# A change to a kernel

A Trainium2 kernel in Tile for eight cores. Each change is traced through the code before it is run; then its result is given, and at the end why.

## The inputs

From the reference program:

~~~python
D_MODEL = 1024
BATCH = 1
SEQ = 2048
DEPTH = 1
HEAD_DIM = D_MODEL // 16
ATTN_HEADS = 6
ATTN_WIDTH = ATTN_HEADS * HEAD_DIM
ATTN_PATTERNS = ((128, 1), (512, 4), (2048, 16))
HEADS_PER_PATTERN = ATTN_HEADS // len(ATTN_PATTERNS)
CONV_GROUPS = 4
CONV_WIDTH = CONV_GROUPS * HEAD_DIM
CONV_TAPS = 31
LRU_HEADS = 6
LRU_WIDTH = LRU_HEADS * HEAD_DIM
LRU_CONV_TAPS = 4
LRU_C = 8.0
MIX_WIDTH = ATTN_WIDTH + CONV_WIDTH + LRU_WIDTH
D_FF = 4 * D_MODEL
RMS_EPS = 1e-6
LN_EPS = 1e-5
Q0 = 0
K0 = Q0 + ATTN_WIDTH
V0 = K0 + ATTN_WIDTH
CA0 = V0 + ATTN_WIDTH
CG0 = CA0 + CONV_WIDTH
LG0 = CG0 + CONV_WIDTH
LX0 = LG0 + LRU_WIDTH
IN_COLS = LX0 + LRU_WIDTH
kernel_name = "hymba_style_conv_dilattn_rglru_block"
_drawn_inputs = setup_float32
def setup_float32(seed: int = 0) -> dict:
    key = jax.random.key(0)
    ks = jax.random.split(key, 20)
    n = jax.random.normal
    f32 = jnp.float32
    x = n(ks[0], (BATCH, SEQ, D_MODEL), f32)
    norm1_g = 1.0 + 0.02 * n(ks[1], (DEPTH, D_MODEL), f32)
    w_in = n(ks[2], (DEPTH, D_MODEL, IN_COLS), f32) * D_MODEL ** -0.5
    conv_dw_w = n(ks[3], (DEPTH, CONV_TAPS, CONV_WIDTH), f32) * CONV_TAPS ** -0.5
    conv_dw_b = 0.02 * n(ks[4], (DEPTH, CONV_WIDTH), f32)
    conv_ln_g = 1.0 + 0.02 * n(ks[5], (DEPTH, CONV_WIDTH), f32)
    conv_ln_b = 0.02 * n(ks[6], (DEPTH, CONV_WIDTH), f32)
    lru_conv_w = n(ks[7], (DEPTH, LRU_CONV_TAPS, LRU_WIDTH), f32) * LRU_CONV_TAPS ** -0.5
    lru_conv_b = 0.02 * n(ks[8], (DEPTH, LRU_WIDTH), f32)
    blk = LRU_WIDTH // LRU_HEADS
    lru_wa = n(ks[9], (DEPTH, LRU_HEADS, blk, blk), f32) * blk ** -0.5
    lru_ba = 0.02 * n(ks[10], (DEPTH, LRU_WIDTH), f32)
    lru_wx = n(ks[11], (DEPTH, LRU_HEADS, blk, blk), f32) * blk ** -0.5
    lru_bx = 0.02 * n(ks[12], (DEPTH, LRU_WIDTH), f32)
    a_c = jax.random.uniform(ks[13], (DEPTH, LRU_WIDTH), f32, 0.9, 0.999)
    a0 = a_c ** (1.0 / LRU_C)
    lru_lambda = jnp.log(a0) - jnp.log1p(-a0)
    w_out = n(ks[14], (DEPTH, MIX_WIDTH, D_MODEL), f32) * MIX_WIDTH ** -0.5
    norm2_g = 1.0 + 0.02 * n(ks[15], (DEPTH, D_MODEL), f32)
    w_up = n(ks[16], (DEPTH, D_MODEL, D_FF), f32) * D_MODEL ** -0.5
    w_down = n(ks[17], (DEPTH, D_FF, D_MODEL), f32) * D_FF ** -0.5
    final_g = 1.0 + 0.02 * n(ks[18], (D_MODEL,), f32)
    return {"x": x, "norm1_g": norm1_g, "w_in": w_in, "conv_dw_w": conv_dw_w, "conv_dw_b": conv_dw_b,
            "conv_ln_g": conv_ln_g, "conv_ln_b": conv_ln_b, "lru_conv_w": lru_conv_w, "lru_conv_b": lru_conv_b,
            "lru_wa": lru_wa, "lru_ba": lru_ba, "lru_wx": lru_wx, "lru_bx": lru_bx, "lru_lambda": lru_lambda,
            "w_out": w_out, "norm2_g": norm2_g, "w_up": w_up, "w_down": w_down, "final_g": final_g}
def setup_float32(seed=0):
    import zlib
    import numpy as np
    out = dict(_drawn_inputs(seed))
    spreads = {}
    factors = {'norm1_g': 5.126,
     'conv_dw_b': 31.836,
     'conv_ln_g': 59.464,
     'conv_ln_b': 64.0,
     'lru_ba': 21.866,
     'lru_bx': 43.41,
     'norm2_g': 10.456,
     'final_g': 25.334,
     'lru_conv_b': 5.156}
    for name, (base, spread) in spreads.items():
        noise = np.random.default_rng([zlib.crc32(name.encode()), seed]).standard_normal(out[name].shape)
        drawn = base * np.exp(spread * noise) if base else spread * noise
        out[name] = __import__('jax').numpy.asarray(drawn.astype(out[name].dtype))
    for name, factor in factors.items():
        out[name] = (out[name] * factor).astype(out[name].dtype)
    return out
def setup_inputs():
    return {k: jnp.asarray(v).astype(jnp.bfloat16) for k, v in setup_float32(0).items()}
~~~

## The kernel

This version passes the check below.

~~~python
import numpy as np
import ml_dtypes
import concourse.bass as bass
import concourse.tile as tile
from concourse import mybir
from concourse.dve_ops import TENSOR_TENSOR_REDUCE_ADD_MIN
from concourse.libnrt import PhysicalAddress, get_dma_mask_from_physical, logical_to_physical_core_id
from concourse.kernels.custom_comms.mesh import (
    tile_mesh_allgather_device,
    tile_mesh_alltoall_device,
)
BF = mybir.dt.bfloat16
F32 = mybir.dt.float32
ACT = mybir.ActivationFunctionType
ALU = mybir.AluOpType
AX = mybir.AxisListType
GROUPS = [list(range(8))]
BIG = 1.0e30
D = 1024
def input_shard_spec():
    return {}
def _tables():
    p = np.arange(128)
    ident = np.eye(128, dtype=np.float32)
    nat = (p % 16) * 8 + p // 16
    perm = np.zeros((128, 128), np.float32)
    perm[p, nat] = 1.0
    def neg(dist, ok):
        return np.where(ok, -dist, -BIG).astype(np.float32)
    kk = np.arange(256)
    d1 = nat[:, None] + 128 - kk[None, :]
    t1 = np.zeros((2, 128, 2, 256), np.float32)
    for later in range(2):
        for a in range(2):
            t1[later, :, a] = neg(d1, (d1 >= 0) & (d1 <= 128) & ((kk >= 128) | (later + a > 0)))
    base = lambda a: 256 * (p % 8) + 128 * a + 8 * (p // 8)
    own = 8 * np.arange(256)
    t3 = np.zeros((128, 2, 256), np.float32)
    t2 = np.zeros((2, 128, 2, 512), np.float32)
    for a in range(2):
        dt = base(a)[:, None] - own[None, :]
        t3[:, a] = neg(dt // 16, (dt >= 0) & (dt % 16 == 0))
        for half in range(2):
            shift = 4 if half == 0 else -4
            d = np.concatenate([dt, dt - shift], axis=1)
            t2[half, :, a] = neg(d // 4, (d >= 0) & (d <= 512))
    flags = np.zeros((8, 128, 10), np.float32)
    for c in range(8):
        flags[c, :, 0] = -BIG if c == 0 else 0.0
        flags[c, :, 1] = 0.0 if c == 0 else 1.0
        if c > 0:
            flags[c, :, 2 + c - 1] = 1.0
    slopes = 2.0 ** (-8.0 * np.arange(1, 7) / 6)
    s = [float(slopes[h] * (1, 4, 16)[h // 2]) for h in range(6)]
    qs = np.zeros((128, 3), np.float32)
    for h in range(6):
        qs[(h % 2) * 64 : (h % 2) * 64 + 64, h // 2] = 0.125 / s[h]
    return ident, perm, t1, t2, t3, flags, s, qs
def kernel(tc, ins, outs):
    nc = tc.nc
    out = outs[0]
    bf = lambda a: np.ascontiguousarray(a).astype(ml_dtypes.bfloat16)
    ident_n, perm_n, t1_n, t2_n, t3_n, flags_n, slope, qs_n = _tables()
    i_ident = nc.inline_tensor(bf(ident_n), "c_ident")
    packed = np.concatenate(
        [perm_n, t3_n.reshape(128, 512)], axis=1
    )
    i_pack = nc.inline_tensor(bf(packed), "c_pack")
    i_id32 = nc.inline_tensor(bf(np.tile(np.eye(32, dtype=np.float32), (4, 1))), "c_idsmall")
    i_t1 = nc.inline_tensor(bf(t1_n), "c_tone")
    i_t2 = nc.inline_tensor(bf(t2_n), "c_ttwo")
    flags_n = np.concatenate([flags_n, np.broadcast_to(qs_n, (8, 128, 3))], axis=2)
    i_flags = nc.inline_tensor(np.ascontiguousarray(flags_n), "c_flags")
    x = ins["x"][0]
    w_in = ins["w_in"][0].rearrange("(k p) c -> p k c", p=128)
    w_out = ins["w_out"][0].rearrange("(k p) c -> p k c", p=128)
    w_up = ins["w_up"][0].rearrange("(k p) f -> p k f", p=128)
    w_down = ins["w_down"][0].rearrange("(f p) d -> p f d", p=128)
    pid = nc.sync.partition_id()
    from contextlib import ExitStack
    es = ExitStack()
    with es:
        P = lambda name, bufs=1, **k: es.enter_context(tc.tile_pool(name=name, bufs=bufs, **k))
        cp = P("const")
        wp = P("weights", 6)
        keep = P("keep")
        sm_ = P("small", 4)
        mes = ExitStack()
        es.callback(mes.close)
        M = lambda name, bufs=1, **k: mes.enter_context(tc.tile_pool(name=name, bufs=bufs, **k))
        xp = M("xraw", 5)
        wk = M("work", 2)
        big = M("big")
        pp = P("psum", 1, space=bass.MemoryType.PSUM)
        BANKS = {"z": 4, "S": 2}
        def bank(dtype=F32, tag="z"):
            return pp.tile([128, 512 if dtype == F32 else 1024], dtype, name=f"bank_{tag}", tag=tag, bufs=BANKS[tag])
        turned = pp.tile([128, 2, 512], BF, name="turned")
        summed = pp.tile([128, 4, 128], F32, name="summed")
        ident = cp.tile([128, 128], BF, name="ident")
        rows1 = cp.tile([11, 128], BF, name="rows1")
        nc.scalar.dma_start(rows1[0:8, :], ins["norm1_g"][0].rearrange("(a b) -> a b", b=128))
        nc.scalar.dma_start(rows1[8:11, :], ins["lru_lambda"][0].rearrange("(a b) -> a b", b=128))
        nc.scalar.dma_start(ident[:], i_ident[:])
        rows2 = cp.tile([76, 128], BF, name="rows2")
        nc.gpsimd.memset(rows2[:], 0.0)
        nc.gpsimd.dma_start(rows2[0:62, :], ins["conv_dw_w"][0].rearrange("k (t b) -> (k t) b", b=128))
        nc.gpsimd.dma_start(rows2[64:76, :], ins["lru_conv_w"][0].rearrange("k (t b) -> (k t) b", b=128))
        id32 = cp.tile([128, 32], BF, name="id32")
        nc.gpsimd.dma_start(id32[:], i_id32[:])
        xs_view = x.rearrange("(a p r) d -> r a p d", a=2, r=8)
        xn_view = x.rearrange("(b p) d -> b p d", p=128)
        def load_x(kind, a, dst=None):
            t = dst if dst is not None else xp.tile([128, D], BF, name="xr")
            if kind == "own":
                nc.sync.dma_start(t[:], xs_view[bass.ds(pid, 1), a][0])
            elif kind == "oth":
                nc.sync.dma_start(t[:], xs_view[bass.ds((pid + 4) % 8, 1), a][0])
            else:
                nc.sync.dma_start(t[:], xn_view[bass.ds((pid * 2 + (15 + a)) % 16, 1)][0])
            return t
        x_keep = [keep.tile([128, D], BF, name=f"xk{a}") for a in range(2)]
        xr_nat = [load_x("nat", 0)]
        xr_nat += [load_x("nat", 1 + a, x_keep[a]) for a in range(2)]
        manual = ExitStack()
        es.callback(manual.close)
        E = mybir.EngineType
        manual.enter_context(tc.manual_schedule(engines={E.PE, E.Activation, E.DVE, E.Pool}))
        ones = cp.tile([128, 128], BF, name="ones")
        nc.vector.memset(ones[:], 1.0 / 256)
        minus = cp.tile([128, 128], BF, name="minus")
        nc.vector.memset(minus[:], -1.0 / 256)
        uc2 = big.tile([128, 2, 292], BF, name="uc2")
        lneps = cp.tile([128, 1], F32, name="lneps")
        nc.vector.memset(lneps[:], 1e-5)
        nhalf = cp.tile([128, 2], F32, name="nhalf")
        nc.vector.memset(nhalf[:], -0.5)
        wab = cp.tile([128, 2, 3, 128], BF, name="wab")
        nc.vector.memset(wab[:], 0.0)
        nc.vector.memset(uc2[:, :, 288:292], 0.0)
        centre = cp.tile([128, 128], BF, name="centre")
        nc.vector.tensor_tensor(centre[:], ident[:], ones[:], ALU.subtract)
        ps = bank(BF)
        nc.tensor.transpose(ps[:, 0:11], rows1[:], ident[0:11, 0:11])
        g1c = cp.tile([128, 11], F32, name="g1c")
        nc.vector.tensor_copy(g1c[:], ps[:, 0:11])
        der = cp.tile([128, 32], F32, name="der")
        hba, hbx, sp, nsp, hlg, hlb = (slice(0, 3), slice(3, 6), slice(6, 9), slice(9, 12), slice(12, 14), slice(14, 16))
        dc = lambda s, i: der[:, s.start + i : s.start + i + 1]
        lam = g1c[:, 8:11]
        tmpc = cp.tile([128, 16], F32, name="tmpc")
        nc.vector.tensor_scalar(tmpc[:, 0:3], lam, -1.0, 0.0, ALU.mult, ALU.max)
        nc.vector.tensor_scalar(tmpc[:, 3:6], lam, 1.0, 0.0, ALU.mult, ALU.max)
        nc.vector.tensor_tensor(tmpc[:, 6:9], tmpc[:, 0:3], tmpc[:, 3:6], ALU.add)
        nc.scalar.activation(tmpc[:, 6:9], tmpc[:, 6:9], ACT.Exp, scale=-1.0)
        ps = bank(BF)
        nc.tensor.transpose(ps[:, 0:76], rows2[:], ident[0:76, 0:76])
        hcw = cp.tile([128, 64], BF, name="hcw")
        nc.vector.tensor_scalar_mul(hcw[:], ps[:, 0:64], 0.5)
        rw = cp.tile([128, 12], BF, name="rw")
        nc.vector.tensor_copy(rw[:], ps[:, 64:76])
        ps = bank()
        for g in range(8):
            taps = hcw[:].rearrange("p (q s t) -> p t s q", q=8, s=4)[:, g // 4]
            for s_ in range(4):
                nc.tensor.matmul(
                    ps[s_ * 32 : s_ * 32 + 32, g * 8 : g * 8 + 8],
                    ident[:, (g % 4) * 32 : (g % 4) * 32 + 32],
                    taps[:, s_, :],
                    start=True,
                    stop=True,
                    tile_position=(0, s_ * 32),
                )
        wc4 = cp.tile([128, 64], BF, name="wc4")
        nc.vector.tensor_copy(wc4[:], ps[:, 0:64])
        dcw = big.tile([128, 64, 32], BF, name="dcw")
        drw = cp.tile([128, 12, 128], BF, name="drw")
        def conv_taps(i):
            sl = slice(i * 16, i * 16 + 16)
            nc.vector.tensor_tensor(
                dcw[:, sl, :],
                id32[:].unsqueeze(1).broadcast_to([128, 16, 32]),
                wc4[:, sl].unsqueeze(2).broadcast_to([128, 16, 32]),
                ALU.mult,
            )
        def lru_taps(i):
            sl = slice(i * 4, i * 4 + 4)
            nc.vector.tensor_tensor(
                drw[:, sl, :],
                ident[:].unsqueeze(1).broadcast_to([128, 4, 128]),
                rw[:, sl].unsqueeze(2).broadcast_to([128, 4, 128]),
                ALU.mult,
            )
        rows = [cp.tile([n, 128], BF, name=f"rows_{n}") for n in (9, 14)]
        cols = cp.tile([128, 24], F32, name="cols")
        col = {}
        starts = (0, 9)
        fold = lambda nm: ins[nm][0].rearrange("(a b) -> a b", b=128)
        params = [
            ("rb", 3, fold("lru_conv_b")),
            ("ba", 3, fold("lru_ba")),
            ("bx", 3, fold("lru_bx")),
            ("cb", 2, fold("conv_dw_b")),
            ("lg", 2, fold("conv_ln_g")),
            ("lb", 2, fold("conv_ln_b")),
            ("g2", 8, fold("norm2_g")),
        ]
        def load_rows(some, part):
            at = 0
            for nm, n, src in some:
                nc.gpsimd.dma_start(rows[part][at : at + n, :], src)
                col[nm] = starts[part] + at
                at += n
        def turn_rows(part):
            n = (9, 14)[part]
            ps = bank(BF)
            nc.tensor.transpose(ps[:, 0:n], rows[part][:], ident[0:n, 0:n])
            nc.vector.tensor_copy(cols[:, starts[part] : starts[part] + n], ps[:, 0:n])
        def halve(s_, nm):
            n = s_.stop - s_.start
            nc.vector.tensor_scalar_mul(der[:, s_], cols[:, col[nm] : col[nm] + n], 0.5)
        load_rows(params[:3], 0)
        C = lambda nm, i=0: cols[:, col[nm] + i : col[nm] + i + 1]
        w_qk = wp.tile([128, 8, 768], BF, name="w_qk", tag="w")
        w_vc = wp.tile([128, 8, 896], BF, name="w_vc", tag="w")
        w_lr = wp.tile([128, 8, 768], BF, name="w_lr", tag="w")
        nc.sync.dma_start(w_lr[:, :, 384:768], w_in[:, :, 2048:2432])
        flags = cp.tile([128, 13], F32, name="flags")
        nc.sync.dma_start(flags[:], i_flags[bass.ds(pid, 1)][0])
        qs = flags[:, 10:13]
        xr_own = [load_x("own", a) for a in range(2)]
        for g, nm in enumerate(("lru_wa", "lru_wx")):
            for e in range(2):
                o = e * 64
                nc.sync.dma_start(
                    wab[o : o + 64, g, :, o : o + 64], ins[nm][0].rearrange("(t e) i o -> e i t o", e=2)[e]
                )
        nc.sync.dma_start(w_qk[:, :, 0:384], w_in[:, :, 0:384])
        nc.sync.dma_start(w_qk[:, :, 384:768], w_in[:, :, 384:768])
        pack = cp.tile([128, 640], BF, name="pack")
        nc.sync.dma_start(pack[:], i_pack[:])
        perm = pack[:, 0:128]
        tb3 = pack[:, 128:640].rearrange("p (a k) -> p a k", a=2)
        nc.sync.dma_start(w_vc[:, :, 0:384], w_in[:, :, 768:1152])
        xr_oth = [load_x("oth", a) for a in range(2)]
        nc.sync.dma_start(w_vc[:, :, 384:896], w_in[:, :, 1152:1664])
        tb2 = cp.tile([128, 2, 512], BF, name="tb2")
        nc.sync.dma_start(tb2[:], i_t2[bass.ds(pid // 4, 1)][0])
        tb1 = cp.tile([128, 2, 256], BF, name="tb1")
        nc.sync.dma_start(tb1[:], i_t1[bass.ds((pid + 7) // 8, 1)][0])
        nc.sync.dma_start(w_lr[:, :, 0:384], w_in[:, :, 1664:2048])
        w_o = wp.tile([128, 8, D], BF, name="w_o", tag="w")
        nc.sync.dma_start(w_o[:], w_out)
        w_u = []
        for j in range(4):
            t = wp.tile([128, 8, 1024], BF, name=f"w_u{j}", tag="w")
            nc.sync.dma_start(t[:], w_up[:, :, j * 1024 : (j + 1) * 1024])
            w_u.append(t)
        gf = cp.tile([128, D], BF, name="gf")
        nc.sync.dma_start(gf[:], ins["final_g"][:].partition_broadcast(128))
        xT = big.tile([128, 8, 896], BF, name="xT")
        def rstd_of(ssq, eps=1e-6):
            v = sm_.tile([128, 1], F32, name="msq")
            r = sm_.tile([128, 1], F32, name="rstd")
            nc.gpsimd.tensor_scalar(v[:], ssq, 1.0 / D, eps, ALU.mult, ALU.add)
            nc.gpsimd.tensor_tensor(r[:], v[:], nhalf[:, 0:1], ALU.pow)
            return r
        def norm_of(xr):
            junk = wk.tile([128, D], BF, name="junk", bufs=1)
            ssq = sm_.tile([128, 1], F32, name="ssq")
            nc.scalar.activation(junk[:], xr[:], ACT.Square, accum_out=ssq[:])
            return xr, rstd_of(ssq[:])
        def scaled(xr, r):
            xn = wk.tile([128, D], BF, name="xn", bufs=4)
            nc.vector.tensor_scalar_mul(xn[:], xr[:], r[:])
            return xn
        def flip(xn):
            ps = bank(BF)
            for k in range(8):
                nc.tensor.transpose(ps[:, k * 128 : (k + 1) * 128], xn[:, k * 128 : (k + 1) * 128], ident[:])
            return ps
        def settle(ps, c0):
            nc.vector.tensor_tensor(
                xT[:, :, c0 : c0 + 128],
                ps[:].rearrange("p (k t) -> p k t", k=8),
                g1c[:, 0:8].unsqueeze(2).broadcast_to([128, 8, 128]),
                ALU.mult,
            )
        def zT(w, c0, x0, n):
            ps = bank()
            for k in range(8):
                nc.tensor.matmul(ps[:, 0:n], w[:, k, c0 : c0 + 128], xT[:, k, x0 : x0 + n], start=k == 0, stop=k == 7)
            return ps
        def ztok(w, c0, n, x0):
            ps = bank()
            for k in range(8):
                nc.tensor.matmul(ps[:, 0:n], xT[:, k, x0 : x0 + 128], w[:, k, c0 : c0 + n], start=k == 0, stop=k == 7)
            return ps
        qT = [big.tile([128, 256], BF, name=f"qT{g}") for g in range(3)]
        kT = [big.tile([128, n], BF, name=f"kT{g}") for g, n in ((0, 384), (1, 512), (2, 256))]
        v_own = [big.tile([128, 256], BF, name=f"vo{a}") for a in range(2)]
        v_oth = [big.tile([128, 128], BF, name=f"vx{a}") for a in range(2)]
        v_nat = [big.tile([128, 128], BF, name=f"vn{a}") for a in range(3)]
        def make_q(g):
            ps = zT(w_qk, g * 128, 0 if g else 640, 256)
            if g:
                o_, i_ = qT[g][:].rearrange("p (a m s) -> p s a m", a=2, s=8), ps[:, 0:256].rearrange("p (s a m) -> p s a m", s=8, a=2)
            else:
                o_, i_ = qT[0][:].rearrange("p (a r m) -> p a m r", a=2, r=8), ps[:, 0:256].rearrange("p (a m r) -> p a m r", a=2, r=8)
            nc.scalar.activation(o_, i_, ACT.Identity, scale=qs[:, g : g + 1])
        def make_k(g, x0, n, o=0):
            ps = zT(w_qk, 384 + g * 128, x0, n)
            nc.scalar.copy(kT[g][:, o : o + n], ps[:, 0:n])
        def make_v(dst, c0, n, x0):
            ps = ztok(w_vc, c0, n, x0)
            nc.scalar.copy(dst[:], ps[:, 0:n])
        Y1 = big.tile([128, 2, 68], F32, name="Y1")
        Y23 = big.tile([128, 2, 2, 68], F32, name="Y23")
        Yr = big.tile([128, 2, 2, 68], F32, name="Yr")
        class Unit:
            n_out = 0
            def __init__(self, g, a, h, keys, vals, tb, Y):
                self.n = len(U)
                self.g, self.a, self.h, self.keys, self.vals, self.tb, self.Y = g, a, h, keys, vals, tb, Y
                self.W, self.lo = len(vals) * 128, h * 64
            def scores(self):
                g, W, h, lo, Y = self.g, self.W, self.h, self.lo, self.Y
                S = bank(tag="S")
                nc.tensor.matmul(
                    S[:, 0:W],
                    qT[g][lo : lo + 64, self.a * 128 : (self.a + 1) * 128],
                    kT[g][lo : lo + 64, self.keys : self.keys + W],
                    start=True,
                    stop=True,
                )
                nc.vector.custom_op(
                    TENSOR_TENSOR_REDUCE_ADD_MIN,
                    out=S[:, 0:W],
                    in0=S[:, 0:W],
                    in1=self.tb,
                    s0=3.0e38,
                    s1=-slope[2 * g + h],
                    accum_out=Y[:, 66 + h : 67 + h],
                )
                self.pr = wk.tile([128, 512], BF, name="pr", bufs=3)
                nc.scalar.activation(
                    self.pr[:, 0:W],
                    S[:, 0:W],
                    ACT.Exp,
                    scale=-1.0,
                    bias=Y[:, 66 + h : 67 + h],
                    accum_out=Y[:, 64 + h : 65 + h],
                )
            def turn(self):
                pt = turned[:, self.n % 2, :]
                for b in range(self.W // 128):
                    nc.tensor.transpose(pt[:, b * 128 : (b + 1) * 128], self.pr[:, b * 128 : (b + 1) * 128], ident[:])
                self.pT = wk.tile([128, 512], BF, name="pT", bufs=3)
                nc.vector.tensor_copy(self.pT[:, 0 : self.W], pt[:, 0 : self.W])
            def values(self):
                if self.h == 0:
                    Unit.n_out += 1
                O, lo, vals = summed[:, Unit.n_out % 4, :], self.lo, self.vals
                for b, v in enumerate(vals):
                    nc.tensor.matmul(
                        O[:, lo : lo + 64],
                        self.pT[:, b * 128 : (b + 1) * 128],
                        v[:, lo : lo + 64],
                        start=b == 0,
                        stop=b == len(vals) - 1,
                    )
                if self.h == 1:
                    nc.scalar.copy(self.Y[:, 0:64].bitcast(BF), O[:, 0:128])
        U = []
        for a in range(2):
            for h in range(2):
                U.append(Unit(2, a, h, 0, [v_own[0][:, 128:256], v_own[1][:, 128:256]], tb3[:, a, :], Y23[:, a, 1, :]))
        for a in range(2):
            for h in range(2):
                vals = [v_own[0][:, 0:128], v_own[1][:, 0:128], v_oth[0][:], v_oth[1][:]]
                U.append(Unit(1, a, h, 0, vals, tb2[:, a, :], Y23[:, a, 0, :]))
        for a in range(2):
            for h in range(2):
                U.append(Unit(0, a, h, a * 128, [v_nat[a][:], v_nat[a + 1][:]], tb1[:, a, :], Y1[:, a, :]))
        def step(i):
            if i >= 3:
                U[i - 3].values()
            if 2 <= i <= len(U) + 1:
                U[i - 2].turn()
            if i < len(U):
                U[i].scores()
        mixT = keep.tile([128, 8, 256], BF, name="mixT")
        xr = big.tile([128, 3, 260], BF, name="xrl")
        u = big.tile([128, 3, 256], BF, name="ul")
        av = big.tile([128, 3, 256], F32, name="av")
        bv = big.tile([128, 3, 256], F32, name="bv")
        gg = big.tile([128, 3, 256], BF, name="gg")
        carry = big.tile([128, 6], F32, name="carry")
        every = big.tile([128, 8, 6], F32, name="every")
        sumr = big.tile([128, 3], F32, name="sumr")
        q2 = big.tile([128, 3, 256], F32, name="q2")
        hh = q2
        wv = big.tile([128, 3, 256], BF, name="wv")
        def lru_in(t):
            ps = zT(w_lr, 384 + t * 128, 636, 260)
            nc.scalar.copy(xr[:, t, :], ps[:, 0:260])
            nc.vector.tensor_scalar(xr[:, t, 0:4], xr[:, t, 0:4], flags[:, 1:2], None, ALU.mult)
        def lru_conv(t):
            ps = bank()
            for k in range(4):
                nc.tensor.matmul(ps[:, 0:256], drw[:, k * 3 + t, :], xr[:, t, 1 + k : 257 + k], start=k == 0, stop=k == 3)
            nc.scalar.activation(u[:, t, :], ps[:, 0:256], ACT.Identity, bias=C("rb", t))
        def lru_gates(t):
            ps = bank()
            for g in range(2):
                nc.tensor.matmul(ps[:, g * 256 : (g + 1) * 256], wab[:, g, t, :], u[:, t, :], start=True, stop=True)
            th = wk.tile([128, 2, 256], F32, name="th")
            nc.scalar.activation(th[:, 0, :], ps[:, 0:256], ACT.Tanh, scale=0.5, bias=dc(hba, t), accum_out=sumr[:, t : t + 1])
            nc.scalar.activation(av[:, t, :], th[:, 0, :], ACT.Exp, scale=dc(nsp, t), bias=dc(nsp, t))
            ty = wk.tile([128, 256], F32, name="ty", tag="f1", bufs=4)
            nc.scalar.activation(ty[:], th[:, 0, :], ACT.Tanh, scale=dc(sp, t), bias=dc(sp, t))
            nc.scalar.activation(th[:, 1, :], ps[:, 256:512], ACT.Tanh, scale=0.5, bias=dc(hbx, t))
            a2 = wk.tile([128, 256], F32, name="a2", tag="f1", bufs=4)
            nc.scalar.activation(a2[:], av[:, t, :], ACT.Square)
            nc.vector.scalar_tensor_tensor(q2[:, t, :], a2[:], 1.0, ty[:], ALU.add, ALU.mult)
            nc.vector.scalar_tensor_tensor(wv[:, t, :], th[:, 1, :], 1.0, u[:, t, :], ALU.add, ALU.mult)
        ge, gz = {}, {}
        def gate_in(t):
            ps = gz[t] = zT(w_lr, t * 128, 640, 256)
            ge[t] = wk.tile([128, 256], F32, name="ge", bufs=3)
            nc.scalar.activation(ge[t][:], ps[:, 0:256], ACT.Square)
            nc.vector.tensor_scalar(ge[t][:], ge[t][:], 0.044715, 1.0, ALU.mult, ALU.add)
            nc.vector.tensor_tensor(ge[t][:], ge[t][:], ps[:, 0:256], ALU.mult)
            nc.scalar.activation(ge[t][:], ge[t][:], ACT.Tanh, scale=0.7978845608028654)
        def gate_out(t):
            nc.vector.scalar_tensor_tensor(gg[:, t, :], ge[t][:], 1.0, gz[t][:, 0:256], ALU.add, ALU.mult)
        ucv = big.tile([128, 2, 256], BF, name="ucv")
        usq = big.tile([128, 2, 256], BF, name="usq")
        u4 = big.tile([128, 4, 2, 288], BF, name="u4")
        def glu(t):
            pg = zT(w_vc, 640 + t * 128, 608, 288)
            th = wk.tile([128, 288], F32, name="thc", bufs=1)
            nc.scalar.activation(th[:], pg[:, 0:288], ACT.Tanh, scale=0.5)
            pa = zT(w_vc, 384 + t * 128, 608, 288)
            nc.vector.scalar_tensor_tensor(uc2[:, t, 0:288], th[:], 1.0, pa[:, 0:288], ALU.add, ALU.mult)
            nc.vector.tensor_scalar(uc2[:, t, 0:32], uc2[:, t, 0:32], flags[:, 1:2], None, ALU.mult)
        def lru_local(t):
            nc.vector.tensor_tensor(bv[:, t, :], q2[:, t, :], wv[:, t, :], ALU.mult)
            nc.vector.tensor_tensor_scan(hh[:, t, :], av[:, t, :], bv[:, t, :], 0.0, ALU.mult, ALU.add)
            nc.vector.tensor_copy(carry[:, 3 + t : 4 + t], hh[:, t, 255:256])
        def spread(t):
            for g in range(4):
                ps = bank()
                for s_ in range(4):
                    nc.tensor.matmul(
                        ps[s_ * 32 : s_ * 32 + 32, 0:288],
                        ident[:, g * 32 : g * 32 + 32],
                        uc2[:, t, s_ : 288 + s_],
                        start=True,
                        stop=True,
                        tile_position=(0, s_ * 32),
                    )
                if g % 2:
                    nc.scalar.copy(u4[:, g, t, :], ps[:, 0:288])
                else:
                    nc.vector.tensor_copy(u4[:, g, t, :], ps[:, 0:288])
        def depthwise(t):
            ps = bank()
            for q in range(8):
                for g in range(4):
                    nc.tensor.matmul(
                        ps[g * 32 : g * 32 + 32, 0:256],
                        dcw[:, (t * 4 + g) * 8 + q, :],
                        u4[:, g, t, 2 + 4 * q : 258 + 4 * q],
                        start=q == 0,
                        stop=q == 7,
                        tile_position=(0, g * 32),
                    )
            nc.scalar.activation(ucv[:, t, :], ps[:, 0:256], ACT.Identity, bias=C("cb", t))
        HALVES = [(a, h) for a in range(2) for h in range(2)]
        def project(part, acc, halves=HALVES):
            for a, h in halves:
                if (a, h) not in acc:
                    acc[a, h] = bank(tag="SSzz"[a * 2 + h])
                for k in part:
                    nc.tensor.matmul(
                        acc[a, h][:],
                        mixT[:, k, a * 128 : (a + 1) * 128],
                        w_o[:, k, h * 512 : (h + 1) * 512],
                        start=k == 3,
                        stop=k == 2,
                    )
        def weigh():
            nm = big.tile([128, 2, 3, 2], F32, name="nm")
            lw = big.tile([128, 2, 3, 2], F32, name="lw")
            nc.vector.tensor_copy(nm[:, :, 0, :], Y1[:, :, 66:68])
            nc.vector.tensor_copy(lw[:, :, 0, :], Y1[:, :, 64:66])
            nc.vector.tensor_copy(nm[:, :, 1:3, :], Yr[:, :, :, 66:68])
            nc.vector.tensor_copy(lw[:, :, 1:3, :], Yr[:, :, :, 64:66])
            mn = big.tile([128, 2, 2], F32, name="mn")
            nc.vector.tensor_reduce(mn[:], nm[:].rearrange("p a g h -> p a h g"), axis=AX.X, op=ALU.min)
            nc.vector.tensor_tensor(nm[:], mn[:].unsqueeze(2).broadcast_to([128, 2, 3, 2]), nm[:], ALU.subtract)
            nc.scalar.activation(nm[:], nm[:], ACT.Exp)
            return nm, mn, lw
        def gather_heads(nm, mn, lw):
            nc.vector.tensor_tensor(lw[:], lw[:], nm[:], ALU.mult)
            nc.vector.reduce_sum(mn[:], lw[:].rearrange("p a g h -> p a h g"), axis=AX.X)
            nc.vector.reciprocal(mn[:], mn[:])
            nc.vector.tensor_tensor(nm[:], nm[:], mn[:].unsqueeze(2).broadcast_to([128, 2, 3, 2]), ALU.mult)
            ya = big.tile([128, 2, 3, 128], BF, name="ya")
            for a in range(2):
                for g in range(3):
                    src = (Y1[:, a, 0:64] if g == 0 else Yr[:, a, g - 1, 0:64]).bitcast(BF)
                    nc.vector.tensor_tensor(
                        ya[:, a, g, :].rearrange("p (h d) -> p h d", h=2),
                        src.rearrange("p (h d) -> p h d", h=2),
                        nm[:, a, g, :].unsqueeze(2).broadcast_to([128, 2, 64]),
                        ALU.mult,
                    )
                ps = bank(BF)
                for g in range(3):
                    nc.tensor.transpose(ps[:, g * 128 : (g + 1) * 128], ya[:, a, g, :], perm)
                nc.scalar.copy(mixT[:, 0:3, a * 128 : (a + 1) * 128], ps[:, 0:384].rearrange("p (g t) -> p g t", g=3))
        nn = [norm_of(t) for t in xr_nat]
        nc.scalar.activation(tmpc[:, 9:12], tmpc[:, 6:9], ACT.Ln, bias=1.0)
        nc.scalar.activation(tmpc[:, 12:15], tmpc[:, 9:12], ACT.Exp)
        no = [norm_of(t) for t in xr_own]
        load_rows(params[3:], 1)
        fl = [flip(scaled(*nn[0])), flip(scaled(*nn[1]))]
        settle(fl[0], 512)
        fl.append(flip(scaled(*nn[2])))
        settle(fl[1], 640)
        settle(fl[2], 768)
        lru_taps(0)
        fl = [flip(scaled(*n)) for n in no]
        lru_taps(1)
        lru_taps(2)
        nc.vector.tensor_tensor(tmpc[:, 0:3], tmpc[:, 0:3], tmpc[:, 9:12], ALU.add)
        nc.vector.tensor_scalar_mul(der[:, sp], tmpc[:, 0:3], 4.0)
        nc.vector.tensor_scalar_mul(der[:, nsp], tmpc[:, 0:3], -4.0)
        lru_in(0)
        for a in range(2):
            settle(fl[a], a * 128)
        conv_taps(0)
        conv_taps(1)
        conv_taps(2)
        conv_taps(3)
        manual.close()
        manual.enter_context(tc.manual_schedule(engines={E.Pool}))
        lru_in(1)
        lru_in(2)
        turn_rows(0)
        halve(hba, "ba")
        halve(hbx, "bx")
        for t in range(3):
            lru_conv(t)
        make_q(2)
        lru_gates(0)
        make_k(2, 0, 256)
        lru_gates(1)
        make_q(1)
        lru_gates(2)
        make_k(1, 0, 256)
        sm = sm_.tile([128, 3], F32, name="sm")
        nc.vector.tensor_scalar(sm[:], sumr[:], 256.0, None, ALU.add)
        nc.vector.tensor_tensor(sm[:], sm[:], der[:, nsp], ALU.mult)
        nc.scalar.activation(carry[:, 0:3], sm[:], ACT.Exp)
        nc.scalar.activation(q2[:], q2[:], ACT.Sqrt, scale=0.25)
        no = [norm_of(t) for t in xr_oth]
        make_v(v_own[0], 128, 256, 0)
        make_v(v_own[1], 128, 256, 128)
        step(0)
        lru_local(0)
        glu(0)
        turn_rows(1)
        g2b = cols[:, col["g2"] : col["g2"] + 8]
        halve(hlg, "lg")
        halve(hlb, "lb")
        step(1)
        lru_local(1)
        xn = [scaled(*n) for n in no]
        glu(1)
        step(2)
        lru_local(2)
        tile_mesh_allgather_device(tc, every[:], carry[:], "R p f -> S p R f", replica_groups=GROUPS, stream="lru")
        fl = [flip(t) for t in xn]
        step(3)
        for a in range(2):
            settle(fl[a], 256 + a * 128)
        spread(0)
        make_k(1, 256, 256, 256)
        spread(1)
        step(4)
        make_v(v_oth[0], 128, 128, 256)
        make_v(v_oth[1], 128, 128, 384)
        depthwise(0)
        step(5)
        make_q(0)
        depthwise(1)
        step(6)
        make_k(0, 512, 384)
        ce = [bank() for t in range(2)]
        for t in range(2):
            for s_ in range(2):
                nc.tensor.matmul(ce[t][:, 0:256], (centre if s_ == t else minus)[:], ucv[:, s_, :], start=s_ == 0, stop=s_ == 1)
        for t in range(2):
            nc.scalar.activation(usq[:, t, :], ce[t][:, 0:256], ACT.Square)
        step(7)
        psq = bank()
        for t in range(2):
            nc.tensor.matmul(psq[:, 0:256], ones[:], usq[:, t, :], start=t == 0, stop=t == 1)
        var = wk.tile([128, 256], F32, name="var", tag="f1", bufs=4)
        nc.scalar.activation(var[:], psq[:, 0:256], ACT.Sqrt, bias=lneps[:])
        step(8)
        rs = wk.tile([128, 256], F32, name="rs", tag="f1", bufs=4)
        nc.vector.reciprocal(rs[:], var[:])
        e, th = [], []
        for t in range(2):
            e.append(wk.tile([128, 256], F32, name="lne", tag="f1", bufs=4))
            nc.vector.tensor_tensor(e[t][:], ce[t][:, 0:256], rs[:], ALU.mult)
            th.append(wk.tile([128, 256], F32, name="thl", tag="f1", bufs=4))
            nc.scalar.activation(th[t][:], e[t][:], ACT.Tanh, scale=dc(hlg, t), bias=dc(hlb, t))
        for a in range(3):
            make_v(v_nat[a], 0, 128, 512 + a * 128)
        step(9)
        for t in range(2):
            nc.vector.tensor_scalar(e[t][:], e[t][:], dc(hlg, t), dc(hlb, t), ALU.mult, ALU.add)
            nc.vector.scalar_tensor_tensor(mixT[:, 3 + t, :], th[t][:], 1.0, e[t][:], ALU.add, ALU.mult)
        step(10)
        tile_mesh_alltoall_device(
            tc,
            Yr[:].rearrange("p a g f -> p (a g f)"),
            Y23[:].rearrange("p a g f -> p (a g f)"),
            "R (m S) f -> S (R m) f",
            replica_groups=GROUPS,
        )
        gate_in(0)
        step(11)
        gate_in(1)
        step(12)
        gate_out(0)
        gate_in(2)
        hs = big.tile([128, 8], F32, name="hs")
        hin = big.tile([128, 3], F32, name="hin")
        def resume(t):
            nc.vector.tensor_tensor_scan(hs[:], every[:, :, t], every[:, :, 3 + t], 0.0, ALU.mult, ALU.add)
            sel = sm_.tile([128, 8], F32, name="sel")
            nc.vector.tensor_tensor(sel[:], hs[:], flags[:, 2:10], ALU.mult)
            nc.vector.reduce_sum(hin[:, t : t + 1], sel[:], axis=AX.X)
            nc.vector.tensor_tensor_scan(hh[:, t, :], av[:, t, :], bv[:, t, :], hin[:, t : t + 1], ALU.mult, ALU.add)
            nc.vector.scalar_tensor_tensor(mixT[:, 5 + t, :], hh[:, t, :], 0.5, gg[:, t, :], ALU.mult, ALU.mult)
        gate_out(1)
        step(13)
        resume(0)
        gate_out(2)
        step(14)
        resume(1)
        nm, mn, lw = weigh()
        resume(2)
        acc = {}
        project((3, 4), acc)
        project((5, 6, 7), acc)
        gather_heads(nm, mn, lw)
        w_d = []
        for j in range(4):
            t = wp.tile([128, 8, D], BF, name=f"w_d{j}", tag="w")
            nc.sync.dma_start(t[:], w_down[:, j * 8 : (j + 1) * 8, :])
            w_d.append(t)
        mes.close()
        fp = P("ffn", reuse_waits="tile")
        f2p = P("ffn2", 2, reuse_waits="tile")
        x2 = [fp.tile([128, D], F32, name=f"x2{a}") for a in range(2)]
        x2T = fp.tile([128, 8, 256], BF, name="x2T")
        rsq = fp.tile([128, 2], F32, name="rsq")
        xb = {}
        def residual(a, h):
            sl = slice(h * 512, (h + 1) * 512)
            nc.vector.tensor_tensor(x2[a][:, sl], acc[a, h][:], x_keep[a][:, sl], ALU.add)
            xb[a, h] = f2p.tile([128, 512], BF, name="xb")
            nc.scalar.copy(xb[a, h][:], x2[a][:, sl])
        def refold(a, h):
            pt = bank(BF)
            for k in range(4):
                nc.tensor.transpose(pt[:, k * 128 : (k + 1) * 128], xb[a, h][:, k * 128 : (k + 1) * 128], ident[:])
            nc.vector.tensor_tensor(
                x2T[:, h * 4 : h * 4 + 4, a * 128 : (a + 1) * 128],
                pt[:, 0:512].rearrange("p (k t) -> p k t", k=4),
                g2b[:, h * 4 : h * 4 + 4].unsqueeze(2).broadcast_to([128, 4, 128]),
                ALU.mult,
            )
        prev = None
        for a in range(2):
            for h in range(2):
                project((0, 1, 2), acc, [(a, h)])
                residual(a, h)
                if prev:
                    refold(*prev)
                prev = (a, h)
        refold(*prev)
        for a in range(2):
            junk = f2p.tile([128, D], BF, name="junk")
            ssq = sm_.tile([128, 1], F32, name="ssq")
            nc.scalar.activation(junk[:], x2[a][:], ACT.Square, accum_out=ssq[:])
            nc.vector.tensor_scalar(ssq[:], ssq[:], 1.0 / D, 1e-6, ALU.mult, ALU.add)
            nc.vector.reciprocal(rsq[:, a : a + 1], ssq[:])
        manual.close()
        ffT = fp.tile([128, 32, 256], BF, name="ffT")
        for f2 in range(16):
            ps = bank(tag="z")
            for s_ in range(2):
                f = f2 * 2 + s_
                for k in range(8):
                    nc.tensor.matmul(
                        ps[:, s_ * 256 : (s_ + 1) * 256],
                        w_u[f // 8][:, k, (f % 8) * 128 : (f % 8 + 1) * 128],
                        x2T[:, k, :],
                        start=k == 0,
                        stop=k == 7,
                    )
            rl = f2p.tile([128, 512], BF, name="rl")
            nc.scalar.activation(rl[:], ps[:], ACT.Relu)
            nc.vector.tensor_tensor(ffT[:, f2 * 2 : f2 * 2 + 2, :].rearrange("p f t -> p (f t)"), rl[:], rl[:], ALU.mult)
        outv = out[0].rearrange("(r a p) d -> a p r d", a=2, p=128)
        def down(a, h, f, po):
            nc.tensor.matmul(
                po[:],
                ffT[:, f, a * 128 : (a + 1) * 128],
                w_d[f // 8][:, f % 8, h * 512 : (h + 1) * 512],
                start=f == 0,
                stop=f == 31,
            )
        def rank0(arm):
            base = arm.logical - arm.logical % 8
            return PhysicalAddress.from_phys(logical_to_physical_core_id(base))
        def arrivals(arm, ranks):
            base = arm.logical - arm.logical % 8
            return sum(
                get_dma_mask_from_physical(logical_to_physical_core_id(base + k), int(arm) % 128).bit_count()
                for k in ranks
            )
        def push(cc, arm, dst, src, sem):
            to = rank0(arm)
            cc.remote_dma(
                dst,
                src,
                remote_sem=sem,
                pid=to.pnc,
                routing_id=to.rid,
                dma_engine_mask=get_dma_mask_from_physical(int(arm) % 128, to.phys),
            )
        NEAR, FAR = range(1, 4), range(4, 8)
        rec = fp.tile([128, 8, D], BF, name="rec")
        W = D // 2 + 1
        recn = fp.tile([128, 4, W], F32, name="recn")
        recf = fp.tile([128, 4, W], F32, name="recf")
        slot = lambda k: (recn if k < 4 else recf)[:, k % 4, :]
        for t in (rec, recn, recf):
            nc.gpsimd.memset(t[:], 0.0)
        warm = fp.tile([128, 1], F32, name="warm")
        nc.scalar.activation(warm[:], lneps[:], ACT.Sqrt)
        po = [bank() for _ in range(2)]
        for f in range(32):
            for h in range(2):
                down(0, h, f, po[h])
        ss = sm_.tile([128, 2], F32, name="ss2")
        junk = f2p.tile([128, D], BF, name="junk")
        for h in range(2):
            sl = slice(h * 512, (h + 1) * 512)
            nc.vector.scalar_tensor_tensor(x2[0][:, sl], po[h][:], rsq[:, 0:1], x2[0][:, sl], ALU.mult, ALU.add)
            nc.scalar.activation(junk[:, sl], x2[0][:, sl], ACT.Square, accum_out=ss[:, h : h + 1])
        ssq = sm_.tile([128, 1], F32, name="ssq")
        nc.vector.tensor_tensor(ssq[:], ss[:, 0:1], ss[:, 1:2], ALU.add)
        r = rstd_of(ssq[:])
        yo = fp.tile([128, D], BF, name="yo")
        nc.vector.scalar_tensor_tensor(yo[:], x2[0][:], r[:], gf[:], ALU.mult, ALU.mult)
        with tc.collective(replica_groups=GROUPS, shared_outs=[rec[:]], sems=1, stream="first") as cc:
            for arm in tc.SwitchCoreId([E.Pool], n=128):
                rank = arm.logical % 8
                if rank:
                    push(cc, arm, rec[:, rank, :], yo[:], cc.sems[0])
                else:
                    cc.wait_entry_barrier(synchronizes=[rec[:]])
                    cc.wait_inc(cc.sems[0], arrivals(arm, range(1, 8)), acquire=[rec[:]])
        nc.sync.dma_start(outv[0][:, 0:1, :], yo[:].unsqueeze(1))
        nc.sync.dma_start(outv[0][:, 1:8, :], rec[:, 1:8, :])
        ss = fp.tile([128, 3], F32, name="ss3")
        xl = fp.tile([128, W], F32, name="xl")
        xlb = xl[:, 0 : W - 1].bitcast(BF)
        pre = fp.tile([128, 1], F32, name="pre")
        rt = fp.tile([128, 1], F32, name="rt")
        junk = f2p.tile([128, D], BF, name="junk")
        cuts = (0, 512, 768, 1024)
        for i in range(3):
            sl = slice(cuts[i], cuts[i + 1])
            n = cuts[i + 1] - cuts[i]
            po = bank(tag="z" if i == 1 else "S")
            for f in range(32):
                nc.tensor.matmul(
                    po[:, 0:n],
                    ffT[:, f, 128:256],
                    w_d[f // 8][:, f % 8, sl],
                    start=f == 0,
                    stop=f == 31,
                )
            nc.vector.scalar_tensor_tensor(x2[1][:, sl], po[:, 0:n], rsq[:, 1:2], x2[1][:, sl], ALU.mult, ALU.add)
            nc.scalar.activation(junk[:, sl], x2[1][:, sl], ACT.Square, accum_out=ss[:, i : i + 1])
            nc.vector.tensor_tensor(xlb[:, sl], x2[1][:, sl], gf[:, sl], ALU.mult)
            if i == 1:
                nc.vector.tensor_tensor(pre[:], ss[:, 0:1], ss[:, 1:2], ALU.add)
                nc.vector.tensor_scalar(pre[:], pre[:], 1.0 / D, 1e-6, ALU.mult, ALU.add)
        nc.scalar.activation(rt[:], ss[:, 2:3], ACT.Sqrt, scale=1.0 / D, bias=pre[:])
        nc.vector.reciprocal(xl[:, W - 1 : W], rt[:])
        with tc.collective(replica_groups=GROUPS, shared_outs=[recn[:], recf[:]], sems=3, stream="last") as cc:
            early, near, far = cc.sems
            for arm in tc.SwitchCoreId([E.Pool], n=128):
                rank = arm.logical % 8
                if rank:
                    for i in range(3):
                        sl = slice(cuts[i] // 2, cuts[i + 1] // 2 if i < 2 else W)
                        push(cc, arm, slot(rank)[:, sl], xl[:, sl], early if i < 2 else near if rank in NEAR else far)
                else:
                    cc.wait_entry_barrier(synchronizes=[recn[:], recf[:]])
                    cc.wait_inc(early, 2 * arrivals(arm, range(1, 8)), acquire=[recn[:], recf[:]])
                    cc.wait_inc(near, arrivals(arm, NEAR), acquire=[recn[:]])
                    cc.wait_inc(far, arrivals(arm, FAR), acquire=[recf[:]])
        yl = fp.tile([128, 8, D], BF, name="yl")
        for k in range(8):
            src = slot(k) if k else xl[:]
            nc.vector.tensor_scalar_mul(yl[:, k, :], src[:, 0 : W - 1].bitcast(BF), src[:, W - 1 : W])
            (nc.scalar if k % 2 else nc.sync).dma_start(outv[1][:, k : k + 1, :], yl[:, k : k + 1, :])
~~~

## The check

Each version is built for the chip and then run in the instruction-level simulator with its race detector on. The run must end, and the outputs must be finite and agree with the reference within bounds. A version can fail by a data race, a semaphore race, a deadlock, NaN or inf, wrong values, a read of memory that it has not written, or a refusal by the build. The simulator fills memory that was never written with NaN and refuses most reads of bytes that still belong to an earlier tile. Tile gives a tile its slot at its first write; tiles of one tag take their slots in the order in which the code first writes them, while other ready work may be reordered; a deadlock over slots is found when the kernel is built.

## Change 1, to the kernel above

~~~diff
--- before.py
+++ after.py
@@ -522,17 +522,18 @@
                     nc.tensor.transpose(ps[:, g * 128 : (g + 1) * 128], ya[:, a, g, :], perm)
                 nc.scalar.copy(mixT[:, 0:3, a * 128 : (a + 1) * 128], ps[:, 0:384].rearrange("p (g t) -> p g t", g=3))
         nn = [norm_of(t) for t in xr_nat]
-        nc.scalar.activation(tmpc[:, 9:12], tmpc[:, 6:9], ACT.Ln, bias=1.0)
-        nc.scalar.activation(tmpc[:, 12:15], tmpc[:, 9:12], ACT.Exp)
-        no = [norm_of(t) for t in xr_own]
-        load_rows(params[3:], 1)
+        no = [norm_of(xr_own[0])]
         fl = [flip(scaled(*nn[0])), flip(scaled(*nn[1]))]
         settle(fl[0], 512)
         fl.append(flip(scaled(*nn[2])))
+        no.append(norm_of(xr_own[1]))
+        nc.scalar.activation(tmpc[:, 9:12], tmpc[:, 6:9], ACT.Ln, bias=1.0)
+        nc.scalar.activation(tmpc[:, 12:15], tmpc[:, 9:12], ACT.Exp)
+        load_rows(params[3:], 1)
         settle(fl[1], 640)
         settle(fl[2], 768)
+        fl = [flip(scaled(*n)) for n in no]
         lru_taps(0)
-        fl = [flip(scaled(*n)) for n in no]
         lru_taps(1)
         lru_taps(2)
         nc.vector.tensor_tensor(tmpc[:, 0:3], tmpc[:, 0:3], tmpc[:, 9:12], ALU.add)
~~~

### Trace

1. The diff by hunk, with no judgement.
   - `Ln` into `tmpc[:, 9:12]` and `Exp` into `tmpc[:, 12:15]` move from right after the three `xr_nat` norms to after the third `flip`.
   - `no` is built in two parts: `norm_of(xr_own[0])` before the flips, `norm_of(xr_own[1])` after the third flip. Tags touched: `junk` (1 slot), `ssq`, `msq`, `rstd` (4 slots each).
   - `load_rows(params[3:], 1)`, gpsimd DMAs into `rows[1]` plus entries of `col`, moves behind these.
   - The two own flips move ahead of `lru_taps(0)`. Tags touched: `xn` (4 slots) and PSUM `z` (4 slots).

2. Does every Python name exist at use? `no = [norm_of(xr_own[0])]` then `no.append(...)` gives two pairs before `flip(scaled(*n)) for n in no`. The three-entry `fl` is last used by `settle(fl[2], 768)`, and only then is `fl` rebound. The later `settle(fl[a], a * 128)` sees the two own banks. Names close.

3. Is `tmpc` written before its reader? `Ln` reads columns 6:9, written by the earlier ACT `Exp` with `scale=-1.0`. The DVE reader `tmpc[:, 0:3] ... tmpc[:, 9:12], ALU.add` still comes after `lru_taps(2)`, later in code than the moved `Ln`. Tile tracks that RAW dependence and places the wait. Columns 12:15 have no reader. The DVE write of columns 0:3 does not overlap the columns that `Ln` reads.

4. `rstd`, `msq` and `ssq`, 4 slots each. First writes go nat0, nat1, nat2, own0 into slots 0 to 3; own1 is the fifth and reuses slot 0. Could Pool block in a loop? The own1 `pow` needs nat0's `rstd` released by `scaled(*nn[0])` on DVE. That DVE instruction needs only nat0's `pow`, which is first in Pool order. `msq` slot 0 is read only by nat0's `pow`; `ssq` slot 0 is read by nat0's Pool `tensor_scalar`. All precede own1, so the reuse is forward only.

5. `junk` has one slot, written here by five ACT squares in sequence and read by nobody. Each next write follows the previous ACT use, with Tile supplying any WAW wait. ACT now runs four squares, own1's square, `Ln`, `Exp`; ACT's order is legal provided `xr_own` arrives.

6. Can `xr_own` be held up? Its loads sit on sync behind `w_lr` and `flags`. The `xr` tag has 5 slots: nat0, own0, own1, oth0, oth1, so neither load needs a free-up. The `w` tag has given out at most three slots by then. Nothing before them on sync waits on the moved ACT work.

7. `xn`, 4 slots: nat0, nat1, nat2, own0 take 0 to 3; own1 takes slot 0 after nat0's eight transposes. DVE runs scaled nat0, scaled nat1, settle 0, scaled nat2, settle 1, settle 2, scaled own0, scaled own1. When it reaches own1, settle 0 has already needed those transposes. No cycle.

8. PSUM `z`, 4 slots, by first write: #0 rows1, #1 rows2, #2 the tap matmuls, #3 nat0, #4 nat1, #5 nat2, #6 own0, #7 own1, #8 `lru_in(0)`.
   - #4 needs #0, released by the `g1c` copy; #5 needs #1, released by the `hcw` and `rw` copies; #6 needs #2, released by the `wc4` copy. All these stand earlier on DVE.
   - #7 needs #3, released by `settle(fl[0], 512)`, ahead of scaled own1.
   - #8 needs #4, released by `settle(fl[1], 640)`, ahead of the taps.
   The own settles wait behind `lru_in(0)`'s DVE mask, but #8 does not need their banks. The possible manual-order deadlock is therefore absent.

9. Does `lru_in(0)` read written `xT`? Columns 636 to 895 come from the settles at 512, 640 and 768, all earlier. `lru_taps` writes `drw`, first read in `lru_conv`, still later.

10. `load_rows` now follows own1's two Pool operations. Its DMAs fill 2+2+2+8 = 14 rows of `rows[1]`. `col["cb"]`, `col["lg"]`, `col["g2"]` are first used much later, and `turn_rows(1)` transposes the tile after the loads. The DMA to transpose dependence is Tile's. DMAs on Pool hold nothing that own1's `rstd` needs.

11. Operands, shapes and engines are those already used; only order changes. The riskiest access is own1's bank #7 on slot 3 together with #8, closed by `settle(fl[0], 512)` and `settle(fl[1], 640)` standing earlier on DVE. No fault is found; the forecast is a pass.

Verdict before the run: it passes the check (chance of passing: 95 in 100).

### Result

The version passed the check.

## Why change 1 passed

A near version deadlocked:

~~~text
concourse.bass_interp.DeadlockException: Deadlock detected!
Tile rstd_320 (needed by I-322, InstTensorScalarPtr from kernel.py::266) is waiting for a slot of tag 'rstd' (without tag= or offset=, a tile's tag is its name) of pool 'small' (bufs=4); all of that tag's slots are held by rstd_290, rstd_297, rstd_304, rstd_313.
Tile w_u2_249 (needed by I-250, InstDMACopy from kernel.py::257) is waiting for a slot of tag 'w' of pool 'weights' (bufs=6); all of that tag's slots are held by w_lr_216, w_o_243, w_qk_214, w_u0_245, w_u1_247, w_vc_215.
If the tiles on a line above must be live at the same time, raise bufs= for their tag or give some of them another tag.
[cut]
~~~

From that version to this one:

~~~diff
--- before.py
+++ after.py
@@ -263,6 +263,6 @@
             v = sm_.tile([128, 1], F32, name="msq")
             r = sm_.tile([128, 1], F32, name="rstd")
-            nc.vector.tensor_scalar(v[:], ssq, 1.0 / D, eps, ALU.mult, ALU.add)
-            nc.vector.tensor_scalar(r[:], v[:], -0.5, None, ALU.pow)
+            nc.gpsimd.tensor_scalar(v[:], ssq, 1.0 / D, eps, ALU.mult, ALU.add)
+            nc.gpsimd.tensor_tensor(r[:], v[:], nhalf[:, 0:1], ALU.pow)
             return r
         def norm_of(xr):
@@ -523,15 +523,16 @@
                 nc.scalar.copy(mixT[:, 0:3, a * 128 : (a + 1) * 128], ps[:, 0:384].rearrange("p (g t) -> p g t", g=3))
         nn = [norm_of(t) for t in xr_nat]
-        nc.scalar.activation(tmpc[:, 9:12], tmpc[:, 6:9], ACT.Ln, bias=1.0)
-        nc.scalar.activation(tmpc[:, 12:15], tmpc[:, 9:12], ACT.Exp)
-        no = [norm_of(t) for t in xr_own]
-        load_rows(params[3:], 1)
+        no = [norm_of(xr_own[0])]
         fl = [flip(scaled(*nn[0])), flip(scaled(*nn[1]))]
         settle(fl[0], 512)
         fl.append(flip(scaled(*nn[2])))
+        no.append(norm_of(xr_own[1]))
+        nc.scalar.activation(tmpc[:, 9:12], tmpc[:, 6:9], ACT.Ln, bias=1.0)
+        nc.scalar.activation(tmpc[:, 12:15], tmpc[:, 9:12], ACT.Exp)
+        load_rows(params[3:], 1)
         settle(fl[1], 640)
         settle(fl[2], 768)
+        fl = [flip(scaled(*n)) for n in no]
         lru_taps(0)
-        fl = [flip(scaled(*n)) for n in no]
         lru_taps(1)
         lru_taps(2)
~~~

The easiest place to break is the fifth `rstd`. `sm_ = P("small", 4)` gives that tag four slots, and a slot comes free only when its `nc.vector.tensor_scalar_mul(xn[:], xr[:], r[:])` has read it. DVE follows code order under `tc.manual_schedule`.

In the near version both `rstd_of` operations were `nc.vector`, and `no = [norm_of(t) for t in xr_own]` stood ahead of every `scaled`. The fifth `pow` therefore stood on DVE before the only reads that could free a slot, and DVE waited on itself. The message fits: `rstd_320`, needed by I-322, waits while `rstd_290`, `rstd_297`, `rstd_304` and `rstd_313` hold the tag. The wait of `w_u2_249` is likely a consequence, since the stalled compute never frees a weight slot.

Two differences remove the cycle here. `nc.gpsimd.tensor_tensor(r[:], v[:], nhalf[:, 0:1], ALU.pow)` puts the wait on Pool, leaving DVE free to reach `scaled(*nn[0])`. `no.append(norm_of(xr_own[1]))` also puts the fifth allocation after three `scaled` calls. The kernel before the change had the old order and passed on the Pool lines alone; the new order with DVE arithmetic was not run. The rule, that a slot's releasing read must not stand behind its waiter on one in-order engine, comes from the code and the message.

On a chip. No chip run of this version is shown, and a pass in the simulator leaves that open.

The trace in hindsight. The forecast was right. Step 4 decided it: it counted five `rstd` tiles on four slots and showed that own1's Pool `pow` waits for nat0's `scaled`, a DVE instruction that needs nothing from own1. It did not remark that the same allocation would be fatal with `rstd_of` on DVE in the old order, which the near version's run shows. Steps 7 and 8 recount correctly: own1 takes `xn` slot 0, and banks #7 and #8 follow the settles of #3 and #4. The run settles the slot and bank doubts of steps 4, 7 and 8 for the build.

To carry over. When norms are reordered under a manual schedule or their arithmetic changes engine, count the tiles of each tag against its slots and check that the read freeing the reused slot does not stand later on the engine whose write waits for it.
